# A change to a kernel

A Trainium2 kernel in Tile. Each change is traced through the code before it is run; then its result is given, and at the end why.

## The inputs

From the reference program:

~~~python
D_MODEL = 1024
BATCH = 1
SEQ = 256
DEPTH = 2
N_EVEN = (DEPTH + 1) // 2
N_ODD = DEPTH // 2
EPS = 1e-6
GLA_HEADS = 4
GLA_DK = 64
GLA_DV = 128
GLA_RANK = 16
GLA_TAU = 16.0
GLA_CHUNK = 64
GLA_QK = GLA_HEADS * GLA_DK
GLA_V = GLA_HEADS * GLA_DV
SWA_HEADS = 8
SWA_KV_HEADS = 2
SWA_HEAD_DIM = 64
SWA_GROUP = SWA_HEADS // SWA_KV_HEADS
WINDOW = 128
SWA_BLOCK = 128
SWA_Q = SWA_HEADS * SWA_HEAD_DIM
SWA_KV = SWA_KV_HEADS * SWA_HEAD_DIM
N_BUCKETS = 32
MAX_DISTANCE = 128
IN_SPLITS = (GLA_QK, GLA_QK, GLA_V, GLA_V, GLA_RANK, SWA_Q, SWA_KV, SWA_KV)
IN_COLS = GLA_QK + GLA_QK + GLA_V + GLA_V + GLA_RANK + SWA_Q + SWA_KV + SWA_KV
MIX_OUT = GLA_V + SWA_Q
POOL_WINDOWS = (2, 4, 8, 16)
POOL_GROUP = D_MODEL // 4
D_FF = 4 * D_MODEL
DEPTH_2 = 1
PLE_DIM = 256
MOBA_HEADS = 8
MOBA_HEAD_DIM = D_MODEL // 16
MOBA_WIDTH = MOBA_HEADS * MOBA_HEAD_DIM
MOBA_BLOCK = 256
MOBA_TOPK = 3
MOBA_Q_CHUNK = 64
RET_HEADS = 4
RET_HEAD_DIM = D_MODEL // 8
RET_CHUNK = 256
def setup_inputs(seed=0):
    out = dict(first_inputs(seed))
    for name, value in second_inputs(seed + 1).items():
        if name != "x":
            out[name + "_2"] = value
    return out
def setup_inputs(seed=0):
    import zlib
    import numpy as np
    out = dict(_drawn_inputs(seed))
    spreads = {}
    factors = {'gla_b_gate': 6.075,
     'gla_norm_w': 5.666,
     'attn_sinks': 8.0,
     'attn_norm_2': 3.161,
     'ret_norm_2': 7.448,
     'ffn_norm_2': 11.904,
     'conv_b_2': 31.371,
     'ple_norm_2': 200.0,
     'final_norm_2': 23.822,
     'p_2': 8.0,
     'w_ple_2': 8.0,
     'w_ple_gate_2': 8.0}
    for name, (base, spread) in spreads.items():
        noise = np.random.default_rng([zlib.crc32(name.encode()), seed]).standard_normal(out[name].shape)
        drawn = base * np.exp(spread * noise) if base else spread * noise
        out[name] = __import__('jax').numpy.asarray(drawn.astype(out[name].dtype))
    for name, factor in factors.items():
        out[name] = (out[name] * factor).astype(out[name].dtype)
    return out
~~~

## The kernel

This version passes the check below. Parts that the changes do not touch are left out, as marked.

~~~python
from contextlib import ExitStack
import numpy as np
import concourse.bass as bass
import concourse.tile as tile
from concourse import mybir
from concourse.masks import make_identity
from concourse._compat import with_exitstack
F32 = mybir.dt.float32
F32R = mybir.dt.float32r
BF16 = mybir.dt.bfloat16
I32 = mybir.dt.int32
AF = mybir.ActivationFunctionType
ALU = mybir.AluOpType
AX = mybir.AxisListType
P = 128
S = 256
D = 1024
KC = 8
UNIT = 2048
EPS = 1e-6
GN_EPS = 1e-5
WINDOWS = (2, 4, 8, 16)
NEG = -1e30
def kform(w, kper):
    k, n = w.shape
    u = k // (P * kper)
    return w.reshape(u, kper, P, n).transpose(0, 2, 1, 3).reshape(u, P, kper * n)
def bform(w, nper=2 * P):
# ... lines 29 to 33 left out
COL = {}
def _col_layout():
    at = 0
    for name, n in (
        [("c", 8)]
        + [(f"{k}{l}{j}", 8) for l in range(2) for j in range(2) for k in ("nw", "bsh", "bsc")]
        + [("attn", 8), ("ffn", 8), ("ple", 8), ("cw0", 22), ("cw1", 22), ("cw2", 22), ("cb", 22), ("bg", 2), ("gnw", 1)]
    ):
        COL[name] = (at, n)
        at += n
    return at
NCOL = _col_layout()
def buckets(dist):
    half = 16
# ... lines 48 to 51 left out
def constants():
# ... lines 53 to 65 left out
    sm = np.ones((P, 2 * S), np.float32)
# ... lines 67 to 79 left out
    band = np.zeros((P, 3, 4, P), np.float64)
# ... lines 81 to 85 left out
def pack(inputs):
# ... lines 87 to 112 left out
    gq, gk, gv, gg, glr, sq, sk, sv = (
# ... lines 114 to 123 left out
    out["pool_w"] = a["pool_w"][0].reshape(4, 2, P, 256).transpose(2, 0, 1, 3).reshape(P, UNIT)
    out["w1"] = np.stack([bform(a["mlp_w1"][l]) for l in range(2)])
# ... lines 126 to 137 left out
    out["pT"] = a["p_2"][0, 0].T.reshape(2, P, S).transpose(1, 0, 2).reshape(P, 2 * S)
    out.update(constants())
    return {k: np.ascontiguousarray(v) for k, v in out.items()}
class Ada:
    pass
class Job:
    def __init__(self, load, parts):
        self.load, self.parts = load, list(parts)
    def fetch(self):
# ... lines 147 to 152 stand in the diff
    def __init__(self, ctx, tc, a, out):
        self.tc, self.nc, self.a, self.out = tc, tc.nc, a, out
        PS = bass.MemoryType.PSUM
# ... lines 156 to 162 stand in the diff
        self.dgp = pool("diag", 2)
        self.ap = pool("rows", 3)
        self.bgq = []
        self.accp = pool("acc", 2, space=PS)
        self.wkp = pool("wk", 4, space=PS)
        self.dp = pool("dram", 1, space=bass.MemoryType.DRAM)
        self.uid = 0
    def by_hand(self):
        return self.tc.manual_schedule(engines={mybir.EngineType.DVE, mybir.EngineType.Activation})
    def table(self, name="natural_log_exp_and_others"):
        self.tc.keep_in_program_order(self.nc.scalar.preload_act_table_set(name))
    def name(self, s):
        self.uid += 1
        return f"{s}_{self.uid}"
    def g(self, shape, name="g", dtype=F32):
        n = int(np.prod(shape[1:]))
        assert n <= (2048 if dtype == BF16 else 1024)
        t = self.gp.tile([shape[0], n], dtype, tag="g", name=self.name(name))
        if len(shape) == 2:
            return t
        if len(shape) == 3:
            return t.rearrange("p (a b) -> p a b", a=shape[1])
        return t.rearrange("p (a b c) -> p a b c", a=shape[1], b=shape[2])
    def sm(self, n, name="s"):
        return self.tp.tile([P, 16], F32, tag="sm", name=self.name(name))[:, :n]
    def bank(self, name="bk"):
        return self.wkp.tile([P, 512], F32, tag="wk", name=self.name(name))
    def accs(self):
        return [self.accp.tile([P, D], F32, tag="acc", name=self.name("acc")) for _ in range(2)]
    def dma(self, out, in_):
        self.nc.sync.dma_start(out, in_)
    def col(self, name, i=None):
        at, n = COL[name]
        return self.colpack[:, at : at + n] if i is None else self.colpack[:, at + i : at + i + 1]
    def row(self, tensor_ap, n, name):
        t = self.g([P, n], name) if n >= 512 else self.cp.tile([P, n], F32, name=name)
        self.dma(t, bass.AP(tensor=tensor_ap.tensor, offset=tensor_ap.offset, ap=[[0, P], [1, n]]))
        return t
    def bg(self, n=1, ahead=1):
        for _ in range(n):
            if not self.bgq:
                return
            for j in self.bgq[:ahead]:
                j.fetch()
            self.bgq[0].parts.pop(0)()
            if not self.bgq[0].parts:
                self.bgq.pop(0)
    def prefetch(self, ahead):
        for j in self.bgq[:ahead]:
            j.fetch()
    def take(self, job, ahead=1):
        while job in self.bgq:
            self.bg(1, ahead)
        return job.w
    def unit_job(self, src, k, n=UNIT):
        def load():
            raw = self.fetch(src, n)
            job.upper, job.lower, job.w = self.unit_halves(raw, k, n)
        def part(i):
            job.upper[i]()
            job.lower[i]()
        job = Job(load, [lambda i=i: part(i) for i in range(n // 1024)])
        return job
    def split(self, hi, lo, src):
        self.nc.scalar.copy(hi, src)
        self.nc.vector.tensor_sub(lo, src, hi.bitcast(F32))
    def fetch(self, src, n=UNIT):
        raw = self.rawp.tile([P, UNIT], F32, tag="raw", name=self.name("raw"))
# ... lines 231 to 244 stand in the diff
            u()
            l()
        return w
    def mm3(self, out, l, r, start, stop):
        mm = self.nc.tensor.matmul
# ... lines 250 to 256 stand in the diff
            for c in range(0, n, 512):
                e = min(n, c + 512)
# ... lines 259 to 265 stand in the diff
    def bform(self, out, xT, w, c, ks, first, last):
# ... lines 267 to 273 stand in the diff
            )
    def acts(self, name="hT"):
        return (
            self.hp.tile([P, KC, S], F32R, tag="hh", name=self.name(name)),
            self.hp.tile([P, KC, S], F32R, tag="hl", name=self.name(name)),
        )
    def rsig(self, out, ms, scale, eps):
        t = self.sm(int(np.prod(out.shape[1:])), "ln")
        if len(out.shape) == 3:
            t = t.rearrange("p (a b) -> p a b", a=out.shape[1])
        self.nc.scalar.activation(t, ms, AF.Ln, bias=eps, scale=scale)
        self.nc.scalar.activation(out, t, AF.Exp, scale=-0.5)
    def squares(self, src, vector=False):
        junk = self.g([P, D], "junk")
        t = self.sm(1, "st")
# ... lines 289 to 329 stand in the diff
                    for f in splits:
                        f()
                    splits = []
        return turn
    def update(self, tb, acc, G=None):
        nc = self.nc
        x = self.x[tb]
        for h in range(2):
            hs = slice(h * 512, h * 512 + 512)
            if G is None:
                nc.vector.tensor_add(x[:, hs], acc[:, hs], x[:, hs])
            else:
# ... lines 342 to 347 stand in the diff
        o.A = self.cp.tile([P, KC], F32, name=f"A{l}{j}")
        o.B = self.cp.tile([P, KC], F32, name=f"B{l}{j}")
        o.raw = self.cp.tile([P, 2, KC], F32, name=f"ss{l}{j}")
        def ss(kc, t, w):
            nc.vector.scalar_tensor_tensor(w, w, 1.0, self.crow, ALU.mult, ALU.mult, accum_out=o.raw[:, t, kc : kc + 1])
        def ab(k0, k1):
            s = slice(k0, k1)
            t = self.sm(k1 - k0, "t")
            nc.vector.tensor_add(t, o.raw[:, 1, s], self.col(f"bsc{l}{j}")[:, s])
            nc.vector.scalar_tensor_tensor(o.A[:, s], t, 1.0, self.col(f"nw{l}{j}")[:, s], ALU.add, ALU.mult)
            nc.vector.tensor_add(o.B[:, s], o.raw[:, 0, s], self.col(f"bsh{l}{j}")[:, s])
        def ss_job(kc):
            def load():
                job.w = self.fetch(a["ada_ss"][l, j, kc])
            def part(t):
                ss(kc, t, job.w[:, t * D : t * D + D])
                if kc == KC - 1 and t == 1:
                    ab(0, KC)
            job = Job(load, [lambda: part(0), lambda: part(1)])
            return job
        def row_job(key, i, src, bias):
            def load():
                if i == 0:
                    o.acc[key] = self.ap.tile([P, D], F32, tag="acc", name=self.name("racc"))
                    nc.gpsimd.memset(o.acc[key], 0.0)
                    nc.gpsimd.dma_start(o.acc[key][0:1, :], bias)
                job.w = self.fetch(src[i])
            def part(t):
                w = job.w[:, t * D : t * D + D]
                kc = 2 * i + t
                nc.vector.scalar_tensor_tensor(o.acc[key], w, self.ccol[:, kc : kc + 1], o.acc[key], ALU.mult, ALU.add)
            job = Job(load, [lambda: part(0), lambda: part(1)])
            return job
        def fin(key, done):
            parts = [self.g([P, D], "gs", F32R) for _ in range(2)]
            self.split(*parts, o.acc[key])
            for h in range(2):
                hs = slice(h * 512, h * 512 + 512)
                b = self.bank("gb")
                for i in range(2):
                    nc.tensor.matmul(b, self.ones_r, parts[i][:, hs], start=i == 0, stop=i == 1)
                done(hs, b)
        def gate_done(hs, b):
            if hs.start == 0:
                o.G = self.g([P, D], "G")
                if gscale is not None:
                    o.gs = self.row(gscale, D, "gs")
            if gscale is None:
                nc.scalar.copy(o.G[:, hs], b)
            else:
                nc.vector.tensor_mul(o.G[:, hs], b, o.gs[:, hs])
        def shift_done(hs, b):
            if hs.start == 0:
                o.Brow = self.g([P, D], "Brow")
            nc.scalar.copy(o.Brow[:, hs], b)
# ... lines 403 to 406 left out
        o.acc = {}
        o.ss, o.ab = ss, ab
        rows = lambda key, src, bias: [row_job(key, i, src, bias) for i in range(4)]
        o.s_jobs = lambda: [ss_job(kc) for kc in range(KC)]
        o.g_jobs = lambda: rows("g", a["ada_g"][l, j], a["ada_bg"][l, j : j + 1])
        o.p_jobs = lambda: rows("p0", a["ada_p"][0], a["ada_bp"][0:1])
        o.q_jobs = lambda: rows("p1", a["ada_p"][1], a["ada_bp"][1:2])
        o.g_fin = lambda: fin("g", gate_done)
        o.p_fin = lambda: fin("p0", shift_done)
        o.q_fin = lambda: fin("p1", scale_done)
        return o
    def finals(self, accs, xT, units, mid, end, first=True):
        ws = [u() for u, _ in units]
        while self.bgq:
            self.bg()
        for tb in range(2):
# ... lines 423 to 426 left out
    def tok_split(self, src, xT, kc0, tb, scale=None):
# ... lines 428 to 434 left out
        else:
            hi, lo = xT[0][dst], xT[1][dst]
            self.nc.scalar.activation(hi, b, AF.Identity, scale=scale)
            self.nc.vector.scalar_tensor_tensor(lo, b, scale, hi.bitcast(F32), ALU.mult, ALU.subtract)
    def setup(self):
        nc, a = self.nc, self.a
        cp = self.cp
        self.ident = cp.tile([P, P], F32, name="ident")
# ... lines 443 to 452 left out
        self.dma(self.crow, bass.AP(tensor=a["c"].tensor, offset=a["c"].offset, ap=[[0, P], [1, D]]))
# ... lines 454 to 456 left out
        for tb in range(2):
# ... lines 458 to 469 left out
    def scores(self, tb, q, k, bias, nsink, order, fill=0):
        nc = self.nc
        nk = P * (tb + 1)
        per = 512 // nk
# ... lines 474 to 500 left out
    def values(self, tb, state, v, order):
# ... lines 502 to 504 left out
        for hg in range(2):
            pT = self.g([P, tb + 1, 4, P], "pT")
# ... lines 507 to 522 left out
    def hybrid_start(self, ad):
        nc, a = self.nc, self.a
        o = Ada()
        def ss_job(kc):
            def load():
                job.w = [self.g([P, D], "ada") for _ in range(2)]
                for t in range(2):
                    self.dma(job.w[t], a["ada_ss"][0, 0, kc][:, t * D : t * D + D])
            job = Job(load, [lambda: None])
            return job
        mods = [ss_job(kc) for kc in range(KC)]
        was = [self.unit_job(a["wa"][i], 2) for i in range(4)]
# ... lines 535 to 539 left out
        self.bgq = jobs
# ... lines 541 to 546 left out
        xT = self.acts("h0")
        xnT = [self.g([P, 4, S], "xnT") for _ in range(2)]
        xn = [self.g([P, D], "xn") for _ in range(2)]
        rs = [self.rms(self.x[tb], tb == 1) for tb in range(2)]
        for tb in range(2):
            nc.vector.tensor_scalar_mul(xn[tb], self.x[tb], rs[tb])
        def turn(h):
            for tb in range(2):
                b = self.bank("tr")
                for i in range(4):
                    kc = 4 * h + i
                    nc.tensor.transpose(b[:, i * P : i * P + P], xn[tb][:, kc * P : kc * P + P], self.ident)
                nc.scalar.copy(xnT[h][:, :, tb * P : tb * P + P], b.rearrange("p (a b) -> p a b", a=4))
        def mod(kc):
            job = self.bgq.pop(0)
# ... lines 562 to 580 left out
        def upper(job):
            job.upper[0]()
            job.upper[1]()
        turn(0)
        accs = self.accs()
# ... lines 586 to 638 left out
        o.xT, o.accs, o.banks = xT, accs, banks
        return o
    def hybrid(self, ad, nxt, mid, end):
# ... lines 642 to 645 left out
        self.bgq = jsq + g[:2] + jwo[:2] + g[2:] + jwo[2:] + m
        with self.tc.manual_schedule(engines={mybir.EngineType.DVE, mybir.EngineType.Activation, mybir.EngineType.SP}):
            o = self.hybrid_start(ad)
        xT, accs0, banks = o.xT, o.accs, o.banks
        wg, smask, cmask, sink, flip, bias = o.wg, o.smask, o.cmask, o.sink, o.flip, o.bias
        allk = [(k, k) for k in range(KC)]
        sq, lg = o.sq, banks[3]
        w1 = self.take(jsq[0], 3)
# ... lines 654 to 659 left out
        for tb in range(2):
# ... lines 661 to 664 left out
            nc.vector.tensor_scalar(la[:, b], lg[:, b], self.col("bg", b), 0.0, op0=ALU.add, op1=ALU.min)
        nc.scalar.activation(az, az, AF.Exp, scale=-1.0)
        nc.scalar.activation(az, az, AF.Ln, bias=1.0)
# ... lines 668 to 682 left out
        e3 = self.g([P, 8, 64], "e3")
        nc.vector.tensor_sub(e3, cs8[:, :, 63:64].to_broadcast([P, 8, 64]), cs8)
        e1 = self.g([P, 2 * S], "e1")
        e2 = self.g([P, 2 * S], "e2")
        nc.scalar.activation(e2, cs, AF.Exp, scale=-1.0 / 16)
        nc.scalar.activation(e1, cs, AF.Exp, scale=1.0 / 16)
        nc.scalar.activation(e3, e3, AF.Exp, scale=1.0 / 16)
# ... lines 690 to 698 left out
        for tb in range(2):
# ... lines 700 to 707 left out
        for tb in range(2):
            aTs.append(self.g([P, 2, 2, P], "aT"))
            nc.gpsimd.memset(aTs[tb].rearrange("p a b c -> p (a b c)"), 0.0)
        half = lambda h: slice((h // 4) * 64, (h // 4) * 64 + 64)
# ... lines 712 to 731 left out
        for tb in range(2):
# ... lines 733 to 737 left out
        for tb in range(2):
# ... lines 739 to 742 left out
        def within(tb):
            ts = slice(tb * P, tb * P + P)
# ... lines 745 to 771 left out
        def outputs(tb, fill):
            aT = aTs[tb]
            og = self.g([P, 2, 2, P], "og")
            ss = self.sm(4, "ss").rearrange("p (a b) -> p a b", a=2)
# ... lines 776 to 803 left out
        accs = self.accs()
# ... lines 805 to 810 left out
        ws = []
# ... lines 812 to 820 left out
        self.bg(2, 3)
        product(0, 2)
        self.tok_split(og1, mT, 0, 1, self.col("gnw"))
        self.bg(2, 3)
# ... lines 825 to 827 left out
        self.bg(2, 3)
        while self.bgq:
            self.bg(1, 3)
        ad.g_fin()
# ... lines 832 to 835 left out
    def pooling(self, ad):
        nc, a = self.nc, self.a
        o = Ada()
        pT = self.acts("pl")
        band = [self.g([P, 2, 4, P], "band"), self.g([P, 1, 4, P], "band")]
        src = a["band"].rearrange("p (b g t) -> p b g t", b=3, g=4)
        self.dma(band[0], src[:, :2])
# ... lines 843 to 902 stand in the diff
        allk = [(k, k) for k in range(KC)]
        E, R = self.E, self.R
        sT = [None] * 16
        def post(u, b):
            r = self.g([P, 512], "r")
            nc.scalar.activation(r, b, AF.Relu)
            nc.scalar.activation(r, r, AF.Square)
            t = self.g([P, 2, 2, S], "sT", F32R)
            sT[u] = (t[:, 0], t[:, 1])
            self.split(t[:, 0], t[:, 1], r.rearrange("p (a b) -> p a b", a=2))
        def up(u):
            w = self.unit(a["w1"][l, u], KC)
            b = self.bank("up")
# ... lines 916 to 935 stand in the diff
    def mixer2_entry(self, xT):
        nc, a = self.nc, self.a
        o = Ada()
        def load():
# ... lines 940 to 947 stand in the diff
        o.load, o.run = load, run
        return o
# ... lines 950 to 955 stand in the diff
        t = self.g([P, S], "dist")
        self.dma(t, a["dist"])
        nc.scalar.copy(dist, t)
        t = self.g([P, 8, P], "slopes")
        self.dma(t, a["slopes"].rearrange("p (h q) -> p h q", h=8))
        nc.scalar.copy(slopes, t)
        def project(dst, i, j, scale=1.0):
            w = self.unit(a["w_qk"][2 * i + j], KC)
            b = self.bank("qk").rearrange("p (a b) -> p a b", a=2)
            for f in range(2):
                self.bform(b[:, f], xT, w, f * P, allk, True, True)
            nc.scalar.activation(dst[:, 2 * j : 2 * j + 2], b, AF.Copy, scale=scale)
# ... lines 968 to 973 left out
        half = lambda h: slice((h % 2) * 64, (h % 2) * 64 + 64)
        def alibi(b, hh, nk, qk):
            for i, h in enumerate(hh):
                nc.tensor.matmul(b[:, i], *qk(h), start=True, stop=False, skip_group_check=True)
                nc.tensor.matmul(b[:, i], slopes[:, h], dist[:, S - nk :], start=False, stop=True, skip_group_check=True)
# ... lines 979 to 1015 left out
        ws = [self.unit(a["w_rg"][u], 4) for u in range(2)]
# ... lines 1017 to 1048 left out
        accs = self.accs()
        for tb in range(2):
            self.tok_split(rets[tb], mT, 4, tb)
        units = [(lambda u=u: self.unit(a["w_out_2"][u], 2), [(2 * u, 0), (2 * u + 1, 1)]) for u in range(4)]
        self.finals(accs, mT, units, lambda: mid(accs), lambda: end(accs))
    def ffn(self, xT, en, mid, end):
        nc, a = self.nc, self.a
        allk = [(k, k) for k in range(KC)]
        sT = [None] * 11
        def post(j, b):
            up, gt = b[:, :S], b[:, S:]
            u = self.g([P, S], "u")
            nc.scalar.activation(u, up, AF.Identity, bias=self.col("cb", j), scale=self.col("cw2", j))
            nc.vector.scalar_tensor_tensor(u[:, 1:], up[:, : S - 1], self.col("cw1", j), u[:, 1:], ALU.mult, ALU.add)
            nc.vector.scalar_tensor_tensor(u[:, 2:], up[:, : S - 2], self.col("cw0", j), u[:, 2:], ALU.mult, ALU.add)
            nc.scalar.activation(u, u, AF.Gelu_apprx_tanh)
            nc.vector.tensor_mul(u, u, gt)
            d = j // 2
            if j % 2 == 0:
                t = self.g([P, 2, 2, S], "sT", F32R)
                sT[d] = (t[:, 0], t[:, 1])
            self.split(sT[d][0][:, j % 2], sT[d][1][:, j % 2], u)
        def up(j):
            w = self.unit(a["w_ug"][j], KC)
            b = self.bank("up")
            for f in range(2):
# ... lines 1075 to 1089 stand in the diff
                if accs is None:
                    accs = self.accs()
                for tb in range(2):
                    self.aform(accs[tb], sT[e], w, tb, ks, e == 0, False)
        self.table()
        n0 = 11 - R
        units = [(lambda d=d: down(d), ks) for d in range(n0, 11)]
        self.finals(accs, lambda i: sT[n0 + i], units, lambda: mid(accs), lambda: end(accs), first=False)
    def per_layer(self):
        nc, a = self.nc, self.a
        w = self.unit(a["w_ple"], 2)
        pr = self.rawp.tile([P, UNIT], F32, tag="raw", name=self.name("pT"))[:, :512]
        self.dma(pr, a["pT"])
        ph = self.g([P, 2, 2, S], "pT", F32R)
        pT = (ph[:, 0], ph[:, 1])
        self.split(pT[0], pT[1], pr.rearrange("p (a b) -> p a b", a=2))
        out = [self.g([P, D], "ple") for _ in range(2)]
        def half(tb):
# ... lines 1108 to 1114 stand in the diff
        nc, a = self.nc, self.a
# ... lines 1116 to 1168 stand in the diff
            self.update(tb, accs[tb], ad[1, 1].G)
            x = self.x[tb]
            y = self.g([P, D], "y")
            for h in range(2):
                hs = slice(h * 512, h * 512 + 512)
                nc.vector.tensor_mul(y[:, hs], x[:, hs], box["fin"][:, hs])
            r = self.rms(x)
            q = self.squares(y)
            rr = self.sm(1, "rr")
            nc.vector.scalar_tensor_tensor(rr, q, r, r, ALU.mult, ALU.mult)
# ... lines 1179 to 1185 stand in the diff
            box["h4"] = self.acts("h4")
            box["fin"] = self.row(self.r_fin, D, "fin")
            box["e4"] = self.mixer2_entry(box["h4"])
            c4(0, accs)()
# ... lines 1190 to 1196 stand in the diff
            c5(0, accs)()
        def end5(accs):
            box["ple"], half = self.per_layer()
            half(0)
            half(1)
            link(lambda tb: c5(tb, accs), box["e5"])
# ... lines 1203 to 1209 stand in the diff
            c6(0, accs)()
        def end6(accs):
            ws = [self.unit(a["w_pg"][u], 2) for u in range(4)]
            class Gate:
                def __init__(g, tb, at, n):
# ... lines 1215 to 1222 stand in the diff
                def add(g):
                    x = self.x[g.tb][:, g.hs]
                    nc.vector.tensor_mul(g.sg, g.sg, box["ple"][g.tb][:, g.hs])
                    nc.vector.tensor_add(x, x, g.sg)
                def sums(g, ss):
                    nc.scalar.activation(g.sg, self.x[g.tb][:, g.hs], AF.Square, accum_out=ss)
                def scaled(g, o):
                    x = self.x[g.tb][:, g.hs]
                    nc.vector.tensor_mul(o[:, g.hs], x, box["fin2"][:, g.hs])
            def out(tb, o, ss):
                t, r = self.sm(1, "t"), self.sm(1, "r")
                nc.vector.tensor_reduce(t, ss, axis=AX.X, op=ALU.add)
                self.rsig(r, t, 1.0 / D, self.eps)
                for h in range(2):
                    hs = slice(h * 512, h * 512 + 512)
                    if h or tb == 0:
                        nc.vector.tensor_scalar_mul(o[:, hs], o[:, hs], r)
                    else:
                        nc.scalar.activation(o[:, hs], o[:, hs], AF.Copy, scale=r)
                    self.dma(self.out[tb * P : tb * P + P, hs], o[:, hs])
            turn = c6(1, accs)
            g0 = [Gate(0, h * 512, 512) for h in range(2)]
            with self.by_hand():
                os_ = [self.g([P, D], "o") for _ in range(2)]
                ss = [self.sm(2, "ss"), self.sm(3, "ss")]
# ... lines 1248 to 1293 left out
~~~

## The check

Each version is built for the chip and then run in the instruction-level simulator with its race detector on. The run must end, and the outputs must be finite and agree with the reference within bounds. A version can fail by a data race, a semaphore race, a deadlock, NaN or inf, wrong values, a read of memory that it has not written, or a refusal by the build. The simulator fills memory that was never written with NaN and refuses most reads of bytes that still belong to an earlier tile. Tile gives a tile its slot at its first write; tiles of one tag take their slots in the order in which the code first writes them, while other ready work may be reordered; a deadlock over slots is found when the kernel is built.

## Change 1, to the kernel above

~~~diff
--- before.py
+++ after.py
@@ -147,6 +147,14 @@
         if self.load:
             self.load()
             self.load = None
+class Weights:
+    def __init__(self, parts, k):
+        self.per = k // len(parts)
+        v = lambda t: t.rearrange("p (k n) -> p k n", k=self.per)
+        self.parts = [(v(h), v(l)) for _, h, l in parts]
+    def chunk(self, k, c0, c1):
+        h, l = self.parts[k // self.per]
+        return h[:, k % self.per, c0:c1], l[:, k % self.per, c0:c1]
 class Net:
     E = 4
     R = 4
@@ -156,7 +164,7 @@
         pool = lambda name, bufs=1, **k: ctx.enter_context(tc.tile_pool(name=name, bufs=bufs, **k))
         self.cp = pool("const")
         self.rawp = pool("raw", 3)
-        self.wp = pool("split", 4)
+        self.wp = pool("split", 17)
         self.hp = pool("acts", 2)
         self.gp = pool("work", 14)
         self.tp = pool("small", 24)
@@ -231,14 +239,11 @@
         self.dma(raw[:, :n], src)
         return raw
     def unit_halves(self, raw, k, n=UNIT):
-        hi = self.wp.tile([P, UNIT], F32R, tag="hi", name=self.name("hi"))
-        lo = self.wp.tile([P, UNIT], F32R, tag="lo", name=self.name("lo"))
-        v = lambda t: t[:, :n].rearrange("p (k n) -> p k n", k=k)
-        at = lambda t, s: t[:, s : s + 1024]
-        upper = lambda s: lambda: self.nc.scalar.copy(at(hi, s), at(raw, s))
-        lower = lambda s: lambda: self.nc.vector.tensor_sub(at(lo, s), at(raw, s), at(hi, s).bitcast(F32))
-        parts = range(0, n, 1024)
-        return [upper(s) for s in parts], [lower(s) for s in parts], (v(hi), v(lo))
+        tile = lambda s: self.wp.tile([P, 1024], F32R, tag="half", name=self.name(s))
+        parts = [(raw[:, i : i + 1024], tile("hi"), tile("lo")) for i in range(0, n, 1024)]
+        upper = lambda r, h, l: lambda: self.nc.scalar.copy(h, r)
+        lower = lambda r, h, l: lambda: self.nc.vector.tensor_sub(l, r, h.bitcast(F32))
+        return [upper(*p) for p in parts], [lower(*p) for p in parts], Weights(parts, k)
     def unit(self, src, k, n=UNIT):
         upper, lower, w = self.unit_halves(self.fetch(src, n), k, n)
         for u, l in zip(upper, lower):
@@ -250,7 +255,7 @@
         mm(out, l[0], r[0], start=start, stop=False, skip_group_check=True)
         mm(out, l[1], r[0], start=False, stop=False, skip_group_check=True)
         mm(out, l[0], r[1], start=False, stop=stop, skip_group_check=True)
-    def aform(self, out, xT, w, tb, ks, first, last):
+    def aform(self, out, xT, w, tb, ks, first, last, c0=0):
         n = out.shape[-1]
         ts = slice(tb * P, tb * P + P)
         for i, (kx, kw) in enumerate(ks):
@@ -259,7 +264,7 @@
                 self.mm3(
                     out[:, c:e],
                     (xT[0][:, kx, ts], xT[1][:, kx, ts]),
-                    (w[0][:, kw, c:e], w[1][:, kw, c:e]),
+                    w.chunk(kw, c0 + c, c0 + e),
                     first and i == 0,
                     last and i == len(ks) - 1,
                 )
@@ -267,7 +272,7 @@
         for i, (kx, kw) in enumerate(ks):
             self.mm3(
                 out,
-                (w[0][:, kw, c : c + P], w[1][:, kw, c : c + P]),
+                w.chunk(kw, c, c + P),
                 (xT[0][:, kx, :], xT[1][:, kx, :]),
                 first and i == 0,
                 last and i == len(ks) - 1,
@@ -289,41 +294,55 @@
         if vector:
             self.nc.vector.scalar_tensor_tensor(junk, src, 1.0, src, ALU.mult, ALU.mult, accum_out=t)
         else:
-            ss = self.sm(2, "ss")
-            for h in range(2):
-                hs = slice(h * 512, h * 512 + 512)
-                self.nc.scalar.activation(junk[:, hs], src[:, hs], AF.Square, accum_out=ss[:, h : h + 1])
-            self.nc.vector.tensor_add(t, ss[:, 0:1], ss[:, 1:2])
+            self.nc.scalar.activation(junk, src, AF.Square, accum_out=t)
         return t
-    def rms(self, src, vector=False):
-        t = self.squares(src, vector)
+    def root(self, t):
         r = self.sm(1, "r")
         self.rsig(r, t, 1.0 / D, self.eps)
         return r
+    def rms(self, src, vector=False):
+        return self.root(self.squares(src, vector))
     def diag(self, r):
         t = self.dgp.tile([P, P], F32, tag="dg", name=self.name("dg"))
         self.nc.vector.tensor_scalar_mul(t, self.ident, r)
         return t
-    def chain(self, tb, xT, A, B=None, x=None, r=None):
+    def chain(self, tb, xT, A, B=None, x=None, r=None, how="d"):
         nc = self.nc
         if x is None:
             x = self.x[tb]
             r = self.rms(x)
-        dg = self.diag(r)
-        def turn(together=False):
+        if how == "d":
+            dg = self.diag(r)
+        else:
+            xn = self.g([P, D], "xn")
+            for h in range(2):
+                hs = slice(h * 512, h * 512 + 512)
+                if how == "v" or how == "m" and h:
+                    nc.vector.tensor_scalar_mul(xn[:, hs], x[:, hs], r)
+                else:
+                    nc.scalar.activation(xn[:, hs], x[:, hs], AF.Copy, scale=r)
+        def turn(together=False, shared=False):
             splits = []
             for h in range(2):
                 b = self.bank("tr").rearrange("p (a b) -> p a b", a=4)
                 for i in range(4):
                     kc = 4 * h + i
-                    nc.tensor.matmul(b[:, i], x[:, kc * P : kc * P + P], dg, start=True, stop=True)
+                    at = slice(kc * P, kc * P + P)
+                    if how == "d":
+                        nc.tensor.matmul(b[:, i], x[:, at], dg, start=True, stop=True)
+                    else:
+                        nc.tensor.transpose(b[:, i], xn[:, at], self.ident)
                 v = self.g([P, 4, P], "v")
                 if B is None:
                     nc.vector.tensor_mul(v, b, A[:, 4 * h : 4 * h + 4, None].to_broadcast([P, 4, P]))
                 else:
                     for i in range(4):
                         kc = 4 * h + i
-                        nc.scalar.activation(v[:, i], b[:, i], AF.Identity, scale=A[:, kc : kc + 1], bias=B[:, kc : kc + 1])
+                        a_, b_ = A[:, kc : kc + 1], B[:, kc : kc + 1]
+                        if h and shared:
+                            nc.vector.tensor_scalar(v[:, i], b[:, i], a_, b_, op0=ALU.mult, op1=ALU.add)
+                        else:
+                            nc.scalar.activation(v[:, i], b[:, i], AF.Identity, scale=a_, bias=b_)
                 dst = (slice(None), slice(4 * h, 4 * h + 4), slice(tb * P, tb * P + P))
                 splits.append(lambda dst=dst, v=v: self.split(xT[0][dst], xT[1][dst], v))
                 if h or not together:
@@ -342,6 +361,15 @@
                 t = self.g([P, 512], "gy")
                 nc.vector.tensor_mul(t, acc[:, hs], G[:, hs])
                 nc.vector.tensor_add(x[:, hs], x[:, hs], t)
+    def gated(self, tb, acc, G):
+        nc = self.nc
+        ts = [self.g([P, 512], "gy") for _ in range(2)]
+        def mul(h):
+            nc.vector.tensor_mul(ts[h], acc[:, h * 512 : h * 512 + 512], G[:, h * 512 : h * 512 + 512])
+        def add(h):
+            x = self.x[tb][:, h * 512 : h * 512 + 512]
+            nc.vector.tensor_add(x, x, ts[h])
+        return mul, add
     def ada(self, l, j, gscale=None):
         nc, a = self.nc, self.a
         o = Ada()
@@ -843,60 +871,87 @@
         self.dma(band[1], src[:, 2:])
         ht = []
         def load():
-            o.w = self.unit(a["pool_w"], 8)
+            upper, lower, o.w = self.unit_halves(self.fetch(a["pool_w"]), 8)
             o.acc = self.accs()
-        def norm(tb):
+            for f in upper:
+                f()
+            def rest():
+                for f in lower:
+                    f()
+            return rest
+        halves = [slice(i * 512, i * 512 + 512) for i in range(2)]
+        def scaled(tb):
             h = self.g([P, D], "ht")
             ht.append(h)
-            r = self.rms(self.x[tb])
-            hss = [slice(i * 512, i * 512 + 512) for i in range(2)]
-            for hs in hss:
+            for hs in halves:
                 nc.vector.tensor_mul(h[:, hs], self.x[tb][:, hs], ad.Arow[:, hs])
-            for hs in hss:
-                nc.vector.scalar_tensor_tensor(h[:, hs], h[:, hs], r, ad.Brow[:, hs], ALU.mult, ALU.add)
+        def norm(tb, r):
+            for hs in halves:
+                nc.vector.scalar_tensor_tensor(ht[tb][:, hs], ht[tb][:, hs], r, ad.Brow[:, hs], ALU.mult, ALU.add)
         def pool(tb):
             ts = slice(tb * P, tb * P + P)
-            for i in range(2):
-                b = self.bank("pl").rearrange("p (a b) -> p a b", a=4)
-                for k in range(4):
-                    kc = 4 * i + k
-                    f = slice(kc * P, kc * P + P)
-                    g = kc // 2
-                    if tb:
-                        nc.tensor.matmul(b[:, k], ht[0][:, f], band[1][:, 0, g], start=True, stop=False)
-                    nc.tensor.matmul(b[:, k], ht[tb][:, f], band[0][:, tb, g], start=tb == 0, stop=True)
+            bs = [self.bank("pl").rearrange("p (a b) -> p a b", a=4) for _ in range(2)]
+            for src in range(tb + 1):
+                for kc in range(8):
+                    f, g = slice(kc * P, kc * P + P), kc // 2
+                    m = band[0][:, tb, g] if src == tb else band[1][:, 0, g]
+                    nc.tensor.matmul(
+                        bs[kc // 4][:, kc % 4], ht[src][:, f], m, start=src == 0 and kc % 4 == 0, stop=src == tb, skip_group_check=True
+                    )
+            def split(i):
                 ks = slice(4 * i, 4 * i + 4)
-                self.split(pT[0][:, ks, ts], pT[1][:, ks, ts], b)
+                self.split(pT[0][:, ks, ts], pT[1][:, ks, ts], bs[i])
+            return split
         def mix(tb):
             for g in range(4):
-                kg = slice(2 * g, 2 * g + 2)
-                w = (o.w[0][:, kg], o.w[1][:, kg])
-                self.aform(o.acc[tb][:, g * S : g * S + S], pT, w, tb, [(2 * g, 0), (2 * g + 1, 1)], True, True)
-        o.load, o.norm, o.pool, o.mix = load, norm, pool, mix
+                self.aform(o.acc[tb][:, g * S : g * S + S], pT, o.w, tb, [(k, k) for k in (2 * g, 2 * g + 1)], True, True)
+        o.load, o.scaled, o.norm, o.pool, o.mix = load, scaled, norm, pool, mix
         return o
     def entry(self, srcs, xT):
         nc = self.nc
         allk = [(k, k) for k in range(KC)]
         o = Ada()
         tok = []
+        def fetch():
+            o.parts = [self.unit_halves(self.fetch(s), KC) for s in srcs]
+            o.ws = [w for _, _, w in o.parts]
+        def upper(u):
+            for f in o.parts[u][0]:
+                f()
+        def lower(u, part=None):
+            fs = o.parts[u][1]
+            for f in fs if part is None else fs[part : part + 1]:
+                f()
         def load():
-            o.ws = [self.unit(s, KC) for s in srcs]
-        def run(tb):
-            t = self.g([P, len(srcs), S], "tok")
+            fetch()
+            for u in range(len(srcs)):
+                upper(u)
+                lower(u)
+        o.fetch, o.upper, o.lower = fetch, upper, lower
+        def run(tb, post=None, between=None):
+            n = len(srcs)
+            t = self.g([P, n, S], "tok")
+            tok.append(t)
             for u, w in enumerate(o.ws):
+                if between and tb == 0 and u == n - 1:
+                    between()
                 b = self.bank("en")
                 self.aform(b[:, :S], xT, w, tb, allk, True, True)
                 nc.scalar.copy(t[:, u], b[:, :S])
-            tok.append(t)
-        def fin(post):
-            for u in range(len(srcs)):
-                b = self.bank("et")
-                for f in range(2):
-                    for tb in range(2):
-                        c = f * S + tb * P
-                        nc.tensor.transpose(b[:, c : c + P], tok[tb][:, u, f * P : f * P + P], self.ident)
-                post(u, b)
-        o.load, o.run, o.fin = load, run, fin
+                if post and u:
+                    fin(u - 1, post)
+            if post:
+                if between:
+                    between()
+                fin(n - 1, post)
+        def fin(u, post):
+            b = self.bank("et")
+            for f in range(2):
+                for tb in range(2):
+                    c = f * S + tb * P
+                    nc.tensor.transpose(b[:, c : c + P], tok[tb][:, u, f * P : f * P + P], self.ident)
+            post(u, b)
+        o.load, o.run = load, run
         return o
     def mlp(self, l, xT, en, mid, end):
         nc, a = self.nc, self.a
@@ -916,20 +971,20 @@
             for f in range(2):
                 self.bform(b[:, f * S : f * S + S], xT, w, f * P, allk, True, True)
             return b
-        b = up(E)
-        en.fin(post)
+        first = []
+        en.run(1, post, lambda: first.append(up(E)))
         accs = None
         down = lambda d: self.unit(a["w2"][l, d], 2)
         ks = [(0, 0), (1, 1)]
         for u in range(E, 16):
-            post(u, b if u == E else up(u))
+            post(u, first[0] if u == E else up(u))
             d = u - E
             w = down(d)
             if accs is None:
                 accs = self.accs()
             for tb in range(2):
                 self.aform(accs[tb], sT[d], w, tb, ks, d == 0, False)
-            self.bg(4)
+            self.bg(3 + d % 2 if l == 0 else 4)
         n0 = 16 - R
         units = [(lambda d=d: down(d), ks) for d in range(n0, 16)]
         self.finals(accs, lambda i: sT[n0 + i], units, lambda: mid(accs), lambda: end(accs), first=False)
@@ -940,8 +995,10 @@
             o.ws = [self.unit(a["w_vv"][u], 2) for u in range(4)]
             o.accs = self.accs()
             o.mv, o.rv = self.g([P, 2, 512], "mv"), self.g([P, 2, 512], "rv")
-        def run(tb):
+        def run(tb, between=None):
             for u in range(4):
+                if between and u == 3:
+                    between()
                 self.aform(o.accs[tb], xT, o.ws[u], tb, [(2 * u, 0), (2 * u + 1, 1)], u == 0, u == 3)
             nc.scalar.copy(o.mv[:, tb], o.accs[tb][:, :512])
             nc.vector.tensor_copy(o.rv[:, tb], o.accs[tb][:, 512:])
@@ -950,6 +1007,7 @@
     def mixer2(self, xT, en, mid, end):
         nc, a = self.nc, self.a
         allk = [(k, k) for k in range(KC)]
+        en.run(1)
         mv, rv = en.mv, en.rv
         both = self.g([P, 10, P], "alibi", BF16)
         dist, slopes = both[:, 8:].rearrange("p a b -> p (a b)"), both[:, :8]
@@ -1075,15 +1133,15 @@
                 self.bform(b[:, f * S : f * S + S], xT, w, f * P, allk, True, True)
             return b
         E, R = 4, 4
-        b = up(E)
+        first = []
         self.table("gelu_apprx_tanh_and_others")
-        en.fin(post)
+        en.run(1, post, lambda: first.append(up(E)))
         accs = None
         down = lambda d: self.unit(a["w_down"][d], 2)
         ks = [(0, 0), (1, 1)]
         for d in range(E // 2, 11):
             for j in (2 * d, 2 * d + 1):
-                post(j, b if j == E else up(j))
+                post(j, first[0] if j == E else up(j))
             e = d - E // 2
             if e < 11 - R:
                 w = down(e)
@@ -1108,7 +1166,7 @@
             for h in range(2):
                 hs = slice(h * 512, h * 512 + 512)
                 b = self.bank("ple")
-                self.aform(b, pT, (w[0][:, :, hs], w[1][:, :, hs]), tb, [(0, 0), (1, 1)], True, True)
+                self.aform(b, pT, w, tb, [(0, 0), (1, 1)], True, True, hs.start)
                 nc.scalar.copy(out[tb][:, hs], b)
         return out, half
     def run(self):
@@ -1116,53 +1174,95 @@
         self.setup()
         ad = {(l, j): self.ada(l, j, self.r_pool if (l, j) == (1, 0) else None) for l in range(2) for j in range(2)}
         E = self.E
-        def link(chain, en):
+        def link(chain, en, fill=0):
             turn = chain(1)
             en.load()
-            en.run(0)
-            turn()
-            en.run(1)
+            def between():
+                turn()
+                self.bg(fill, 2)
+            en.run(0, between=between)
         h1 = self.acts("h1")
         e1 = self.entry([a["w1"][0, u] for u in range(E)], h1)
         def c1(tb, accs):
             self.update(tb, accs[tb], ad[0, 0].G)
-            return self.chain(tb, h1, ad[0, 1].A, ad[0, 1].B)
-        if True:
-            self.hybrid(ad[0, 0], ad[0, 1], lambda accs: c1(0, accs)(), lambda accs: link(lambda tb: c1(tb, accs), e1))
+            return self.chain(tb, h1, ad[0, 1].A, ad[0, 1].B, how="m")
         d = ad[1, 0]
-        fin = lambda f: Job(None, [f])
-        self.bgq = (
-            ad[0, 1].g_jobs()
-            + d.p_jobs()
-            + [fin(ad[0, 1].g_fin)]
-            + d.q_jobs()
-            + [fin(d.p_fin)]
-            + d.g_jobs()
-            + [fin(d.q_fin)]
-            + ad[1, 1].s_jobs()
-            + [fin(d.g_fin)]
-        )
+        def end1(accs):
+            fin = lambda f: Job(None, [f])
+            self.bgq = (
+                ad[0, 1].g_jobs()
+                + d.p_jobs()
+                + [fin(ad[0, 1].g_fin)]
+                + d.q_jobs()
+                + [fin(d.p_fin)]
+                + d.g_jobs()
+                + [fin(d.q_fin)]
+                + ad[1, 1].s_jobs()
+                + [fin(d.g_fin)]
+            )
+            link(lambda tb: c1(tb, accs), e1, 6)
+        self.hybrid(ad[0, 0], ad[0, 1], lambda accs: c1(0, accs)(), end1)
         box = {}
         def mid(accs):
-            box["pl"] = self.pooling(d)
-            self.update(0, accs[0], ad[0, 1].G)
-            box["pl"].norm(0)
+            pl = box["pl"] = self.pooling(d)
+            with self.by_hand():
+                self.update(0, accs[0], ad[0, 1].G)
+                sq = self.squares(self.x[0])
+                pl.scaled(0)
+                r = self.root(sq)
+                lower = pl.load()
+                pl.norm(0, r)
+                lower()
         def end(accs):
             pl = box["pl"]
-            pl.load()
-            pl.pool(0)
-            pl.mix(0)
-            self.update(1, accs[1], ad[0, 1].G)
-            pl.norm(1)
             h3 = box["h3"] = self.acts("h3")
-            pl.pool(1)
-            c3(0)()
-            pl.mix(1)
-            box["e3"] = self.entry([a["w1"][1, u] for u in range(E)], h3)
-            link(c3, box["e3"])
-        def c3(tb):
-            self.update(tb, box["pl"].acc[tb], d.G)
-            return self.chain(tb, box["h3"], ad[1, 1].A, ad[1, 1].B)
+            e3 = box["e3"] = self.entry([a["w1"][1, u] for u in range(E)], h3)
+            e3.fetch()
+            G, A, B = d.G, ad[1, 1].A, ad[1, 1].B
+            with self.by_hand():
+                e3.upper(0)
+                mul, add = self.gated(1, accs[1], ad[0, 1].G)
+                mul(0)
+                mul(1)
+                split = pl.pool(0)
+                split(0)
+                split(1)
+                pl.mix(0)
+                add(0)
+                add(1)
+                sq = self.squares(self.x[1])
+                pl.scaled(1)
+                r = self.root(sq)
+                e3.upper(1)
+                mul, add = self.gated(0, pl.acc[0], G)
+                mul(0)
+                pl.norm(1, r)
+                mul(1)
+                add(0)
+                split = pl.pool(1)
+                split(0)
+                add(1)
+                split(1)
+                pl.mix(1)
+                sq = self.squares(self.x[0])
+                e3.lower(0, 0)
+                turn = self.chain(0, h3, A, B, self.x[0], self.root(sq), "d")
+                e3.lower(0, 1)
+                e3.upper(2)
+                e3.lower(1, 0)
+                turn(True, True)
+                e3.lower(1, 1)
+                mul, add = self.gated(1, pl.acc[1], G)
+                mul(0)
+                mul(1)
+                e3.lower(2)
+                e3.upper(3)
+                add(0)
+                add(1)
+                sq = self.squares(self.x[1])
+                e3.lower(3)
+                turn = self.chain(1, h3, A, B, self.x[1], self.root(sq), "d")
+            e3.run(0, between=turn)
         self.mlp(0, h1, e1, mid, end)
         self.bgq = ad[1, 1].g_jobs() + [Job(None, [lambda: None, ad[1, 1].g_fin])]
         def c4(tb, accs):
@@ -1179,7 +1279,7 @@
             r2 = self.sm(1, "r2")
             self.rsig(r2, rr, 1.0 / D, self.eps)
             nc.vector.tensor_mul(r2, r2, r)
-            turn = self.chain(tb, box["h4"], self.col("attn"), None, y, r2)
+            turn = self.chain(tb, box["h4"], self.col("attn"), None, y, r2, how="s")
             nc.vector.tensor_scalar_mul(x, y, r)
             return turn
         def mid4(accs):
@@ -1190,7 +1290,7 @@
         self.mlp(1, box["h3"], box["e3"], mid4, lambda accs: link(lambda tb: c4(tb, accs), box["e4"]))
         def c5(tb, accs):
             self.update(tb, accs[tb])
-            return self.chain(tb, box["h5"], self.col("ffn"))
+            return self.chain(tb, box["h5"], self.col("ffn"), how="m")
         def mid5(accs):
             box["h5"] = self.acts("h5")
             box["e5"] = self.entry([a["w_ug"][j] for j in range(4)], box["h5"])
@@ -1203,7 +1303,7 @@
         self.mixer2(box["h4"], box["e4"], mid5, end5)
         def c6(tb, accs):
             self.update(tb, accs[tb])
-            return self.chain(tb, box["h6"], self.col("ple"))
+            return self.chain(tb, box["h6"], self.col("ple"), how="s")
         def mid6(accs):
             box["h6"] = self.acts("h6")
             box["fin2"] = self.row(self.r_fin2, D, "fin2")
@@ -1215,8 +1315,7 @@
                     g.tb, g.n, g.hs = tb, n, slice(at, at + n)
                     g.b = self.bank("pg")[:, :n]
                     for u in range(4):
-                        w = (ws[u][0][:, :, g.hs], ws[u][1][:, :, g.hs])
-                        self.aform(g.b, box["h6"], w, tb, [(2 * u, 0), (2 * u + 1, 1)], u == 0, u == 3)
+                        self.aform(g.b, box["h6"], ws[u], tb, [(2 * u, 0), (2 * u + 1, 1)], u == 0, u == 3, at)
                 def sigmoid(g):
                     g.sg = self.g([P, g.n], "sg")
                     nc.scalar.activation(g.sg, g.b, AF.Sigmoid)
~~~

### Trace

1. Hunks in order.
- `Weights`: maps chunk k to part `k // per`.
- Pool `split`: bufs 4 to 17; tags `hi`, `lo` become one tag `half` of [P,1024] f32r.
- `unit_halves` returns `Weights`; `aform` (`c0`), `bform`: use `w.chunk`.
- `squares`: one 1024-wide activation. `root` split out.
- `chain`: modes d, m, s, v; new `xn` in tag `g`; PE transposes into `wk` banks; `shared` moves half the affine to VectorE.
- `gated`: two `gy` tiles.
- `pooling`: deferred `lower`; `pool` takes two `wk` banks and changes start flags; `mix` indices.
- `entry`: `fin` interleaved in `run`; `between` hook.
- `mlp`, `mixer2`, `ffn`: `en.run(1)` moved inside; `bg` counts.
- `per_layer`, `Gate`: pass `c0`.
- `run`: `bgq` set in `end1`; `mid`, `end` rewritten under `by_hand`.

2. SBUF size. Old `split`: 2 tags × 4 × 8192 B = 65536 B. New: 17 × 4096 = 69632 B, 4096 B more. Known pools: raw 3×8192 = 24576, acts 2 tags × 2 × 8192 = 32768, work 14×4096 = 57344, small 24×64 + 2×32 = 1600, diag 2×512 = 1024, rows 3×4096 = 12288. Sum with split: 199232 B. The skill's usable figure of about 208 KiB leaves about 13600 B for `const`. The `const` allocations are mostly left out, so the total cannot be formed; with x (2×4096) probably in it, the margin is small. This stays open.

3. `Weights.chunk`. n=2048, k=8: 2 parts, per=4, rows of 256; chunk 5 is part 1, row 1, raw columns 1280..1535 = 5×256. For k=2: per=1, rows of 1024. For k=4: per=2, rows of 512. In `mix`, g=1 used `w[:, 2:4]` with local 0,1 and now uses global 2,3: same bytes. `per_layer` h=1: `c0=512`, columns 512..1023, as `hs` gave. `Gate`: `c0=at`, likewise. Are any tuple-style uses of `w` left? Lines 562–638 and 654–820 are left out; the printed callers all go through `aform` or `bform`.

4. PSUM flags in `pool`. tb=0: src=0 only; `start` true at kc=0 and kc=4, the first matmul in each bank. The Trainium skill, PSUM — Partial Sum Buffer, states that a start clears the written bits of the whole bank on the quadrants written, and later matmuls overwrite where bits are clear. M=128 covers all four quadrants. So kc=1..3 overwrite columns 128..511. tb=1: src=0 does the same and sets bits; src=1 has `start` false throughout and adds onto each. No second start lands in either bank. Matmuls complete in program order, so the sum is `ht[0]·band[1] + ht[1]·band[0][:,1]`, the old result. `skip_group_check=True` is set on these.

5. `mix` in `acc`: g=0 and g=1 share bank 0; g=1's start clears bits after g=0's group has ended, data stays. Correct values remain.

6. `chain` modes. d computes xᵀ·diag(r); m/s compute (x·r)ᵀ by fp32 transpose with fp32 `ident` into an fp32 bank. Mode m: h=0 ScalarE, h=1 VectorE; s: both ScalarE. In c4, `xn` is y·r2, while `tensor_scalar_mul(x, y, r)` writes x only. The `shared` `tensor_scalar` has one PSUM tensor input and two fp32 pointer scalars: legal; b·A+B equals the activation form. With shared, h=1's bank is read by VectorE only.

7. Order of xT writes against reads in `entry`. `run(0, between)`: u=0..2 read xT block 0, `between()` at u=3 writes block 1, u=3 reads block 0. `run(1, post, between)`: the `tb == 0` test fails, so `up(E)` runs once, after the loop; `first[0]` exists. `fin(0)` runs at u=1 after `t[:,0]` of tb=1 is copied; `tok[1]` is appended beforehand. `fin(3)` last. `up(E)` reads both blocks, both written by then. `mixer2_entry.run(0)` calls `turn` at u=3; `en.run(1)` opens `mixer2` before `mv`, `rv` are read.

8. Background queue. `hybrid` drains `bgq` before `mid`; `end1` assigns the new queue afterwards. Parts: 8+8+1+8+1+8+1+16+1 = 52. `link` takes 6; mlp l=0 takes d=0..11: 6×3+6×4 = 42; 48 in all, and `finals` drains 4 before `mid` reads `G`, `Arow`, `Brow`. `rows` tag, 3 slots: g, p0, p1 fetched; g_fin precedes p1's parts, and the fourth is written after g_fin. `bg(6, 2)` fetches raw slots whose readers are VectorE ops on `racc` that need only the memset and bias DMA.

9. `wk` banks, 4. Mlp entry: `en` bank, `et` bank, `up` bank held across `fin(3)`: at most 3, and each `en` bank is freed by its copy. In `end`: `pool(0)` 2 banks, released by splits; `pool(1)` 2; `turn(True, True)` 2, released by the affine into v. No point needs five.

10. `acc` tag, 2 slots, under manual order. `pl.load()` names two tiles, first written in `mix(0)` and `mix(1)`. `mix(0)` needs old `accs[0]` released: `update(0)` in `mid`. `mix(1)` needs `accs[1]`: read by `mul(0)`, `mul(1)` at the top of `end`, ahead in VectorE order. Both releases precede their waiters.

11. `half` tag, 17 slots. In `finals` of mlp 0: four down units, 16 tiles. `mid` writes pool_w hi tiles after tb=0 only, if tb=1's matmuls follow `mid` (lines 423–426 left out). First hi takes slot 17; the second hi and both lo tiles wait on down unit 0's tiles, freed by tb=1's matmuls on TensorE. Those need sT, the weights and `accs[1]`, all written before `mid`; nothing in `mid` feeds them, and `mid` issues no TensorE work. The wait clears. In `end`: pool_w 4 until `mix(1)`, upper(0), upper(1) 4 more; after `mix(1)` e3 reaches 16. In `link`: `en.load()` 16 tiles wait on the previous units' matmuls, issued earlier. `up(E)` needs 4 while unit 3 is in its last use; units 0..2 are freed.

12. `raw` tag, 3 slots, in `end`. `e3.fetch()` issues four DMAs; raw 3 waits for raw 0, read by upper(0), lower(0,0), lower(0,1). Its first reader `e3.upper(3)` comes after those in ScalarE order, and `lower(0,1)` depends on nothing later. No other DMA is issued inside the block, so the SP wait blocks nothing needed. Raw 2 may wait on pool_w's raw, released by `lower()` in `mid`.

13. Tag `g`, 14 slots, at `end`. Long-lived: G01, Gd, gs, Arow, Brow, band×2, ht0 = 8, with sT freed by tb=1's matmuls. Add gy×2, junk, ht1: 12 at most, G01 gone after the muls. Second gy pair is written after `add` frees the first. In `mid`, four sT are live with G01, Gd, Arow, Brow, band×2: 10, plus gy, junk, ht: 13. In mlp 0, sT about 5, r, gate rows and `gs` pairs stay under 14 in the printed lines. Acts: `h3` first written after h1's last read: 2 slots.

14. Weighing. No printed line gives a certain fault. Possible ones, in order met: SBUF refusal from the extra 4096 B with `const` unseen; a slot deadlock under manual order in `half` or `g`. The riskiest new access is the src=1 accumulation in `pool(1)`, closed by `start=src == 0 and kc % 4 == 0`. The forecast is a pass.

Verdict before the run: it passes the check (chance of passing: 66 in 100).

### Result

The version was refused by the build.

~~~text
ValueError: Not enough space for pool "rows" with 12 kb per partition, max_allocated=0 in MemoryType.SB. There was 8.75 kb per partition left
  Pool allocated at kernel.py:164
  line 1390, in kernel: build(tc, a, out)
~~~

## Trying a fix

The message says that pool "rows", at line 164, needs 12 kb per partition and finds 8.75 kb: 3.25 kb short. Its 12 kb are three [P, D] fp32 tiles, as before. `pool("split", 17)` set the refusal off: 17 × 4096 = 69632 B, against 2 × 4 × 8192 = 65536 B for the old `hi` and `lo`. No other pool's count changed and no printed hunk adds a `const` tile, so "rows" previously found 12.75 kb. Step 2 counted the extra 4096 B but left the total open. A repair has to return at least 3.25 kb. Sixteen half slots return 4 kb and still hold four complete units. Taking a buffer from "rows" would also fit, but would cut the row accumulators, which are not at fault.

~~~diff
--- before.py
+++ after.py
@@ -165,5 +165,5 @@
         self.cp = pool("const")
         self.rawp = pool("raw", 3)
-        self.wp = pool("split", 17)
+        self.wp = pool("split", 16)
         self.hp = pool("acts", 2)
         self.gp = pool("work", 14)
~~~

"rows" now finds 12.75 kb for its 12 kb. The new risk is slots: in `mid` the first pool_w half also waits for a down unit's tb=1 matmuls. Those need nothing written in `mid`, so the wait should clear; in `end`, `mix(1)` frees pool_w before e3 needs all sixteen slots. The order of that TensorE work rests on left-out `finals` lines, and a deadlock or race hidden by the refusal may still show. A pass is likelier than not. Chance of passing: 77 in 100.

The patched version passed the check.

The pass confirms that sixteen half slots fit and that no slot deadlock or race lay behind the refusal in the check; the patched version was not run on a chip. The patch cures the fault for the check, since the demand itself shrinks. It gives up one spare half slot and keeps the rest of the change. The forecast's order of TensorE work in `finals` was guessed at left-out lines.

## Why change 1 failed

The rule comes from the code and the message: a pool costs `bufs` times the largest tile for each tag, and all SBUF pools open at the same time must fit in a partition together. Before the change, `split` at 64 KiB left 0.75 KiB to spare after `rows`, by arithmetic; the patched count gives the same total. The refusal names `rows`, the last SBUF pool opened, although `rows` itself did not grow.

On a chip. The build refuses this version, so no program exists and nothing reaches a chip.

The trace in hindsight. Step 2 counted the growth and the remainder of about 13600 B correctly, then stopped: "the total cannot be formed". Step 14 listed the SBUF refusal first among the possible faults and still forecast a pass. It assumed unchecked that the resident tiles fit in about 13600 B.

A lower bound could be formed from the printed lines:
- `self.x`, two 1024-wide tiles: 8192 B.
- `self.crow`, loaded with `[1, D]`: 4096 B.
- `ident`: 512 B.
- `colpack`, with `NCOL` = 8 + 96 + 24 + 88 + 3 = 219 columns: 876 B.
- `o.A`, `o.B`, `o.raw` for four `ada` calls: 512 B.

These total 14188 B, already about 600 B over, before `ones_r`. This takes `x`, `crow` and `colpack` as fp32 tiles in `const`, which is likely though their allocation lines are left out. Against the skill's approximate 208 KiB, the message implies about 16.7 KiB for `const`.

The second risk, a deadlock in `half` or `g`, did not show in the patched version, which has 16 and 14 slots.

Step 12 places `lower(0,0)` and `lower(0,1)` in ScalarE order. `lower` calls `nc.vector.tensor_sub`, so they run on VectorE, and `e3.upper(3)` waits for them through the DMA of raw 3; the conclusion that this wait clears still holds. Step 13 counts `gs` as live in `end`, but its last read is in `gate_done`, which `finals` drains from `bgq` before `mid`; this only makes the bound of 12 looser.

To carry over. When a change raises the SBUF demand, by more `bufs`, larger tiles, a new tag or a new pool, and the known pools leave only a small remainder of the usable 208 KiB, add up a lower bound for the resident tiles from the shapes at their uses before calling the total unknown. If that bound exceeds the remainder, forecast a build refusal.
